# A change to a kernel

A Trainium2 kernel in raw Bass. Each change is traced through the code before it is run; then its result is given, and at the end why.

## The inputs

From the reference program:

~~~python
D_MODEL = 2048
BATCH = 1
SEQ = 256
DEPTH = 1
N_META = 16
BLOCK_Q = 128
D_MIX = D_MODEL
D_ATTN = D_MIX // 2
D_CONV = D_MIX - D_ATTN
ATTN_HEAD_DIM = 128
N_ATTN_HEADS = D_ATTN // ATTN_HEAD_DIM
CONV_GROUP_DIM = 128
N_CONV_GROUPS = D_CONV // CONV_GROUP_DIM
GROUP_DIM = 128
N_GROUPS = D_MIX // GROUP_DIM
CONV_WIDTH = 3
D_FF = -(-8 * D_MODEL // (3 * 256)) * 256
D_IN = 3 * D_ATTN + 3 * D_CONV + N_ATTN_HEADS
EPS = 1e-6
NEG = -1e30
GRID_W = 64
CTX_LEN = 256
MLA_HEADS = 8
MLA_NOPE = 128
MLA_ROPE = 64
MLA_V = 128
MLA_Q_RANK = 512
MLA_KV_RANK = 512
MLA_SCALE = (MLA_NOPE + MLA_ROPE) ** -0.5
ROPE_BASE = 10000.0
NA_HEADS = 4
NA_HEAD_DIM = 128
NA_KH = 8
NA_KW = 16
NA_SCALE = NA_HEAD_DIM ** -0.5
FN_GROUPS = 4
FN_CH = 128
MLA_WIDTH = MLA_HEADS * MLA_V
NA_WIDTH = NA_HEADS * NA_HEAD_DIM
FN_WIDTH = FN_GROUPS * FN_CH
MIX_WIDTH = MLA_WIDTH + NA_WIDTH + FN_WIDTH
IN_SPLITS = (MLA_Q_RANK, MLA_KV_RANK, MLA_ROPE, NA_WIDTH, NA_WIDTH, NA_WIDTH, FN_WIDTH)
def setup_inputs(seed=0):
    out = dict(first_inputs(seed))
    for name, value in second_inputs(seed + 1).items():
        if name != "x":
            out[name + "_2"] = value
    return out
def setup_inputs(seed=0):
    import zlib
    import numpy as np
    out = dict(_drawn_inputs(seed))
    spreads = {}
    factors = {'out_gain': 3.505,
     'norm_ffn': 4.808,
     'final_norm': 2.731,
     'g_attn_2': 8.0,
     'g_ffn_2': 4.315,
     'g_q_2': 8.0,
     'g_kv_2': 8.0,
     'na_rpb_2': 8.0,
     'conv_b_2': 4.97,
     'g_final_2': 2.781}
    for name, (base, spread) in spreads.items():
        noise = np.random.default_rng([zlib.crc32(name.encode()), seed]).standard_normal(out[name].shape)
        drawn = base * np.exp(spread * noise) if base else spread * noise
        out[name] = __import__('jax').numpy.asarray(drawn.astype(out[name].dtype))
    for name, factor in factors.items():
        out[name] = (out[name] * factor).astype(out[name].dtype)
    return out
~~~

## The kernel

This version passes the check below. Parts that the changes do not touch are left out, as marked.

~~~python
from contextlib import ExitStack
import numpy as np
import concourse.bass as bass
from concourse import mybir
F32 = mybir.dt.float32
F32R = mybir.dt.float32r
ALU = mybir.AluOpType
ACT = mybir.ActivationFunctionType
AX_X = mybir.AxisListType.X
P = 128
D = 2048
KT = D // P
# ... lines 13 to 15 left out
HEADS = 8
# ... lines 17 to 22 left out
NA_HEADS = 4
# ... lines 24 to 27 left out
HW = 256
# ... lines 29 to 35 left out
LAST_FIRST = (2, 3, 0, 1)
# ... lines 37 to 61 left out
LAYERS = ([Layer("kv1", 1, 8, 4, x_at=(12, 14, 15, 17, 18, 20, 22, 24, 25, 27, 28, 30)), Layer("f1", 1, 1, 2, tiles=1),
# ... lines 63 to 66 left out
          + [Layer("joint", 2, 2, 4, loop=False, x_at=(0, 1, 2, 3, 4, 4, 5, 5, 6, 6, 7, 7)), Layer("kr", 1, 1, 2, tiles=1),
             Layer("xonly", 3, 2, 4, loop=False, x_at=(0, 2, 4, 6)),
             Layer("vn", 1, 2, 4, tiles=4), Layer("uk", 1, 4, 1), Layer("uq", 1, 6, 1),
             Layer("uv", 1, 4, 1, tiles=4), Layer("out2", 4, 2, 4, loop=False)]
# ... lines 71 to 86 left out
LY = {_l.name: _l for _l in LAYERS}
# ... lines 88 to 111 left out
def build(nc, tokens, ctx_tokens, cols_d, tables1_d, tables2_d, stream, mod_stream, c_rows, na_bias_d, w_fnet_d, out):
    stack = ExitStack()
    with stack:
        def sem(name):
            return stack.enter_context(nc.semaphore(name))
# ... lines 117 to 152 left out
        tmp = at("tmp", [P, 4, HW], F32, o_work)
        sqb = at("sqb", [P, 2, 2, HW], F32, o_work + 4096)
# ... lines 155 to 195 left out
        kn_m = at("kn_m", [P, HEADS, 2 * NX], F32, o + 32768)
        vt_m = at("vt_m", [P, 4, 1024], F32, o + 49152)
# ... lines 198 to 219 left out
        ps = stack.enter_context(nc.psum_tensor("ps", [P, 8, 512], F32))
# ... lines 221 to 234 left out
        first_tokens_in = [sem(f"first_tokens_in{b}") for b in range(2)]
        first_raw_full, first_hi, first_lo, warm_zero = sem("first_raw_full"), sem("first_hi"), sem("first_lo"), sem("warm_zero")
        raw_full = [sem(f"raw_full{s}") for s in range(RING)]
        hi_done = sem("hi_done")
        lo_done = sem("lo_done")
        chunk_used = sem("chunk_used")
        tmp_ready = sem("tmp_ready")
        bank_free = sem("bank_free")
        res_done = sem("res_done")
        wm_full = [sem(f"wm_full{s}") for s in range(2)]
        wm_used = sem("wm_used")
        ctx_dot = sem("ctx_dot")
        mod_done = sem("mod_done")
        gm_done = sem("gm_done")
        sq_ready, sq_added = sem("sq_ready"), sem("sq_added")
        mix_hi, mix_lo, mix_row, k_scaled = sem("mix_hi"), sem("mix_lo"), sem("mix_row"), sem("k_scaled")
        stat_ready, std_ready, inv_ready, rstd_ready = sem("stat_ready"), sem("std_ready"), sem("inv_ready"), sem("rstd_ready")
        sum_sq, sum_added, tile0_done = sem("sum_sq"), sem("sum_added"), sem("tile0_done")
        gsum_step, rstd_copied, qsq_ready, kvsq_ready = sem("gsum_step"), sem("rstd_copied"), sem("qsq_ready"), sem("kvsq_ready")
        csq_ready, csq_added = sem("csq_ready"), sem("csq_added")
        kvsq_added, qsq_added = sem("kvsq_added"), sem("qsq_added")
        cxn_ready, cx_hi, cx_done = sem("cxn_ready"), sem("cx_hi"), sem("cx_done")
        xn_ready, xs_hi, xs_ready = sem("xn_ready"), sem("xs_hi"), sem("xs_ready")
        x_final = sem("x_final")
        hg_ready = sem("hg_ready")
        hu_hi, hu_ready, plain_scaled = sem("hu_hi"), sem("hu_ready"), sem("plain_scaled")
        f_act, f_dve, cq_psum, cq_ready = sem("f_act"), sem("f_dve"), sem("cq_psum"), sem("cq_ready")
        vt_ready, vtok_ready = sem("vt_ready"), sem("vtok_ready")
        s_ready, s_taken, max_ready, exp_ready = sem("s_ready"), sem("s_taken"), sem("max_ready"), sem("exp_ready")
        rsum_ready, p_ready = sem("rsum_ready"), sem("p_ready")
        pt_psum, pt_ready, o_ready, y_ready = sem("pt_psum"), sem("pt_ready"), sem("o_ready"), sem("y_ready")
        conv_u, conv_w0, conv_step, conv_sq = sem("conv_u"), sem("conv_w0"), sem("conv_step"), sem("conv_sq")
        gn_stat, conv_stat, gn_std, gn_r, gn_bc = sem("gn_stat"), sem("conv_stat"), sem("gn_std"), sem("gn_r"), sem("gn_bc")
        gn_y, gn_hi, gn_ready = sem("gn_y"), sem("gn_hi"), sem("gn_ready")
        sg_ready, hv_ready, hid_hi, hid_ready = sem("sg_ready"), sem("hv_ready"), sem("hid_hi"), sem("hid_ready")
        cv_step, pads_zero = sem("cv_step"), sem("pads_zero")
        na_bias_ready = sem("na_bias_ready")
        fn_a, fn_ab, fn_b, fn_sp, fn_c = sem("fn_a"), sem("fn_ab"), sem("fn_b"), sem("fn_sp"), sem("fn_c")
        y2_hi, y2_ready = sem("y2_hi"), sem("y2_ready")
        s2_ready, s2_half, max2_ready, nmax2_ready = sem("s2_ready"), sem("s2_half"), sem("max2_ready"), sem("nmax2_ready")
        s2_bias = sem("s2_bias")
        exp2_ready, rsum2_ready, p2_ready = sem("exp2_ready"), sem("rsum2_ready"), sem("p2_ready")
        pt2_psum, pt2_ready, o2_ready = sem("pt2_psum"), sem("pt2_ready"), sem("o2_ready")
        rot_psum, rot_step, rope_ready, krm_zero = sem("rot_psum"), sem("rot_step"), sem("rope_ready"), sem("krm_zero")
        fin_gained, fin_psum = sem("fin_gained"), sem("fin_psum")
        fin_half = [sem("fin_half0"), sem("fin_half1")]
        out_done = sem("out_done")
        NORMS = {"mix": (N1, KT), "ffn1": (NX, KT), "ctx": (NX, KT), "final1": (NX, KT), "attn2": (NX, KT),
                 "kv": (2 * NX, 4), "q": (NX, 4), "ffn2": (NX, KT), "final2": (NX, KT)}
        NTH = {name: i for i, name in enumerate(NORMS)}
        STAT = {name: NTH[name] - (NTH[name] > NTH["final1"]) for name in NORMS}
        def token_tiles(name):
            n = NORMS[name][0]
            return [(th, min(P, n - th * P)) for th in range(-(-n // P))]
        def token_columns(name):
            whole, rest = divmod(NORMS[name][0], P)
            return [(P, 0, whole)] + ([(rest, whole, whole + 1)] if rest else [])
        def unscaled(n):
            return hu[n // 8][:, n % 8]
        def ffn1_rows(k):
            return xnf[:, 1024 + k % 4 * NX:1024 + k % 4 * NX + NX]
        def ffn1_group(b):
            return xnf[:, 1024:1024 + 4 * NX].rearrange("p (a n) -> p a n", a=4), hs[:, 4 * b:4 * b + 4, 0, :], hs[:, 4 * b:4 * b + 4, 1, :]
        def xn_slots(name):
            return 8 * N1 // NORMS[name][0]
        def xn_tile(name, k):
            n = NORMS[name][0]
            return xnf[:, k % xn_slots(name) * n:k % xn_slots(name) * n + n]
        def tok_std(name):
            return tok[:, 4 * NTH[name]:4 * NTH[name] + 4]
        def tok_inv(name):
            return tok[:, 64 + 4 * NTH[name]:64 + 4 * NTH[name] + 4]
        SPLIT, n_split = {}, 0
        for name in ("ffn1", "attn2", "kv", "q", "ffn2"):
            SPLIT[name] = n_split
            n_split += NORMS[name][1]
        SUMS, ADD0, n_sum, n_add = {}, {}, 0, 0
        for name in ("out1", "dn1c", "out2", "dn2c"):
            SUMS[name], ADD0[name] = n_sum, n_add
            n_sum += LY[name].its * LY[name].halves + 1
            n_add += LY[name].its * LY[name].halves + 1 + (name in FOLDED) + 2 * (name in DIRECT)
        def final_half(ly, it, hf):
            return ly.name in SUMS and it == ly.its - 1 and hf == ly.halves - 1
        def direct(ly, it, hf):
            return ly.name in DIRECT or final_half(ly, it, hf)
        CONCAT, n_concat = {}, 0
# ... lines 321 to 350 left out
        def last_chunk(ly, it, hf):
            return ly.base + (hf + 1) * ly.c - 1 + it * ly.cpi
# ... lines 353 to 446 left out
        def _(act):
            def split_hi(v, slot, turn):
                act.wait_ge(raw_full[slot], 16 * (turn + 1))
                act.wait_ge(chunk_used, v + 1)
                act.activation(hi[:, slot, :], raw[:, slot, :], ACT.Copy).then_inc(hi_done, 1)
            def prepare(ly, it, hf, first=0, last=None):
                for j in range(first, ly.c if last is None else last):
                    a = ahead(ly, it, hf, j)
                    if a is not None:
                        split_hi(*a)
            def second_halves(ly, it, hf, chunk=None):
                act.wait_ge(chunk_used, (last_chunk(ly, it, hf) if chunk is None else chunk) + 5)
                for t in range(2):
                    bank = (2 * hf + t) % 4
                    act.activation(tmp[:, bank, :], ps[:, bank, NX:2 * NX], ACT.Copy).then_inc(tmp_ready, 1)
# ... lines 462 to 470 left out
            def norm_hi(name, dst, shift=None, after=None):
                for k in range(NORMS[name][1]):
                    act.wait_ge(xn_ready, SPLIT[name] + k + 1)
                    if shift is None:
                        act.activation(dst(k), xn_tile(name, k), ACT.Copy).then_inc(xs_hi, 1)
# ... lines 476 to 479 left out
            def first_tile(k):
                act.activation(xs1[:, k, 0, :], h[:, k, :], ACT.Copy, scale=col("norm_mix", k)).then_inc(mix_hi, 1)
# ... lines 482 to 497 left out
            act.wait_ge(chunk_used, 1)
            act.activation(hi[:, 0, 0:CW // 2], raw[:, 0, 0:CW // 2], ACT.Copy).then_inc(first_hi, 1)
# ... lines 500 to 503 left out
            act.activation(hi[:, 0, CW // 2:CW], raw[:, 0, CW // 2:CW], ACT.Copy).then_inc(hi_done, 1)
# ... lines 505 to 513 left out
            def take_plain(hf, chunk):
                act.wait_ge(bank_free, 4 + 2 * hf)
                act.wait_ge(chunk_used, chunk + 5)
                for t in range(2):
                    act.activation(z[:, 2 * hf + t, :], ps[:, (2 * hf + t) % 4, 0:N1], ACT.Copy).then_inc(bank_free, 1)
# ... lines 519 to 530 left out
            take_plain(2, last_chunk(kv, 0, 2))
# ... lines 532 to 537 left out
            take_plain(3, last_chunk(kv, 0, 3))
            prepare(kv, 0, 4, 0, 2)
            act.wait_ge(rstd_ready, NTH["mix"] + 1)
            act.activation(mix_r[:, :], ps[:, 5, 0:N1], ACT.Copy).then_inc(mix_row, 1)
            prepare(kv, 0, 4, 2)
            take_plain(4, last_chunk(kv, 0, 4))
            for hf in range(5, kv.halves):
                prepare(kv, 0, hf)
                take_plain(hf, last_chunk(kv, 0, hf))
# ... lines 547 to 553 left out
            act.activation(pick[0:HEADS, :], ident[0:HEADS, 0:HEADS], ACT.Copy)
            for n in range(16):
                prepare(LY["q1"], 0, n // 4, n % 4, n % 4 + 1)
                if n == 9:
                    act.wait_ge(f_dve, 5)
                    act.activation(flr[0:HEADS, 0, :], fl[0:HEADS, 2, :], ACT.Copy).then_inc(f_act, 1)
                if n % 2 == 0 and n < 12:
# ... lines 561 to 563 left out
                    act.activation(vtok[0:rows, i % 3, 512 * (i // 3):512 * (i // 3) + 512], ps[0:rows, 4 + i % 2, :],
                                   ACT.Copy, scale=tok_inv("mix")[0:rows, i % 3:i % 3 + 1]).then_inc(vtok_ready, 1)
# ... lines 566 to 571 left out
            def normalised(hd):
                for qt in range(2):
                    u = 2 * hd + qt
                    act.wait_ge(rsum_ready, u + 1)
                    act.activation(p1[:, hd % 2, qt, :], p1[:, hd % 2, qt, :], ACT.Copy, scale=att[:, 2, u:u + 1])\
                       .then_inc(p_ready, 1)
            def take_pt(hd):
                act.wait_ge(pt_psum, hd + 1)
                act.activation(pt1[:, 0:2, :], ps[:, 6, :].rearrange("p (k n) -> p k n", k=2), ACT.Copy)
                act.activation(pt1[0:NM, 2, :], ps[0:NM, 7, 0:NX], ACT.Copy).then_inc(pt_ready, 1)
            def take_y(hd):
                act.wait_ge(o_ready, hd + 1)
                act.activation(z[:, 16 + hd, NM:N1], ps[:, 7, NX:2 * NX], ACT.Copy)
# ... lines 585 to 587 left out
            def conv_first(hf):
                kind, g = conv_half(hf)
                if kind == "u":
                    act.wait_ge(conv_u, g + 1)
                    act.activation(z[:, 40 + g, 0:NX], z[:, 32 + g, NM - 2:N1 - 2], ACT.Copy, scale=col("conv1", g)).then_inc(conv_w0, 1)
# ... lines 593 to 601 left out
            def gn_high(b):
                act.wait_ge(gn_y, 4 * b + 4)
                out_ = ysh[:, 4 * b:4 * b + 4, 0, :] if b < 2 else ysc[:, 4 * b - 8:4 * b - 4, 0, :]
                act.activation(out_, gx[:, b % 2 * 4:b % 2 * 4 + 4, :], ACT.Copy).then_inc(gn_hi, 1)
# ... lines 606 to 634 left out
            def plain_hi(n):
                act.activation(unscaled(n)[:, 0, :], hx[:, n, :], ACT.Copy, scale=col("norm_ffn", n)).then_inc(hu_hi, 1)
            def gained(n):
                act.activation(hg[:, n, :], hx[:, n, :], ACT.Copy, scale=gm[:, 2, n:n + 1]).then_inc(hg_ready, 1)
            def final_gained(n):
                act.activation(hg_final[:, n, :], hx[:, n, :], ACT.Copy, scale=col("g_final", n)).then_inc(fin_gained, 1)
# ... lines 641 to 696 left out
            def ffn1_hi(b):
                act.wait_ge(xn_ready, 4 * b + 4)
                rows, part_hi, _ = ffn1_group(b)
                act.activation(part_hi, rows, ACT.Copy).then_inc(xs_hi, 4)
            def gated(ly, gate_src, gate_step, before_last=None):
                part = ly.name == "up1s"
                def body(it):
# ... lines 704 to 724 left out
                    for t in range(2):
                        n = HID[ly.name] + it * 2 + t
                        act.wait_ge(hv_ready, n + 1)
                        act.activation(hid[:, bass.ds(it * 2 + t + ly.tile0, 1), 0, :].rearrange("p a n -> p (a n)"), hv[:, t, :],
                                       ACT.Copy).then_inc(hid_hi, 1)
# ... lines 730 to 792 left out
            def latents(it, hf):
                if (it, hf) == (0, 1):
                    token_std("kv")
                if (it, hf) == (1, 0):
                    act.wait_ge(rstd_ready, NTH["kv"] + 1)
                    act.activation(rstd[:, :], ps[:, 6, :], ACT.Copy).then_inc(rstd_copied, 1)
# ... lines 799 to 803 left out
                if (it, hf) == (2, 0):
                    act.wait_ge(rstd_ready, NTH["q"] + 1)
                    act.activation(rstd_q, ps[:, 5, 0:NX], ACT.Copy).then_inc(rstd_copied, 1)
            residual(LY["xonly"], after_first=latents)
            def exps2(first, hd, scale, local):
                for qt in range(2):
                    u = 2 * (first + hd) + qt
                    if local:
                        act.wait_ge(s2_ready, u + 1)
                        act.activation(p2[:, hd % 2, qt, NX:2 * NX], ps[:, score_bank2(hd, qt, local), NX:2 * NX], ACT.Copy,
                                       scale=scale).then_inc(s2_half, 1)
                for qt in range(2):
                    u = 2 * (first + hd) + qt
                    act.wait_ge(nmax2_ready, u + 1)
                    src = p2[:, hd % 2, qt, :] if local else ps[:, score_bank2(hd, qt, local), :]
                    act.activation(p2[:, hd % 2, qt, :], src, ACT.Exp, bias=att[:, 0, u % 16:u % 16 + 1],
                                   scale=1.0 if local else scale,
                                   accum_out=att[:, 1, u % 16:u % 16 + 1]).then_inc(exp2_ready, 1)
            def take_pt2(n):
                act.wait_ge(pt2_psum, n + 1)
                if n >= 1:
                    act.wait_ge(o2_ready, n)
                for qt in range(2):
                    ins = act.activation(pt2[:, :, qt * P:qt * P + P],
                                         ps[:, 6 + qt, :].rearrange("p (k n) -> p k n", k=4), ACT.Copy)
                ins.then_inc(pt2_ready, 1)
            def take_y2(first, hd, local):
                act.wait_ge(o2_ready, first + hd + 1)
                y = ysb[:, hd, 0, :] if local else ysa[:, hd, 0, :]
                act.activation(y, ps[:, mix_bank2(hd, local), 0:NX], ACT.Copy).then_inc(y2_hi, 1)
            def latent_hi(name, src, dst):
                for k in range(4):
                    act.wait_ge(xn_ready, SPLIT[name] + k + 1)
                    act.activation(dst[:, k, 0, :], src[:, k, :], ACT.Copy).then_inc(xs_hi, 1)
            ly = LY["vn"]
            prepare(ly, 0, 0)
            prepare(ly, 0, 1, 0, 1)
            exps2(0, 0, NA_SCALE, True)
            prepare(ly, 0, 1, 1, 2)
            latent_hi("kv", zj, ckvs)
            prepare(ly, 0, 1, 2)
            for hd in range(NA_HEADS):
                take_pt2(hd)
                if hd >= 1:
                    prepare(LY["uk"], 0, hd - 1)
                if hd + 1 < NA_HEADS:
                    exps2(0, hd + 1, NA_SCALE, True)
# ... lines 851 to 857 stand in the diff
            def fourier_y(g):
                act.wait_ge(fn_c, g + 1)
                act.activation(ysb[:, 4 + g, 0, :], ps[:, 7, 0:NX], ACT.Copy).then_inc(y2_hi, 1)
            for hf in range(LY["uq"].halves):
                second_halves(LY["uq"], 0, hf)
                if hf in (2, 4):
                    fourier_y(hf // 2 - 1)
                if hf in (0, 2, 4):
                    fourier_ab(hf // 2)
# ... lines 867 to 877 stand in the diff
            for hd in range(2, HEADS):
                exps2(NA_HEADS, hd, MLA_SCALE, False)
                take_y2(NA_HEADS, hd - 2, False)
                take_pt2(NA_HEADS + hd - 1)
            take_y2(NA_HEADS, HEADS - 2, False)
            take_pt2(NA_HEADS + HEADS - 1)
            take_y2(NA_HEADS, HEADS - 1, False)
            load_sqrt()
            act.wait_ge(gm_done, 4)
            residual(LY["out2"], sums=True)
            token_std("ffn2")
            prepare(LY["out2"], LY["out2"].its - 1, 1, 3)
            act.wait_ge(mod_done, 1 + MOD_TILES)
            def ffn2_hi(first, tiles):
                for k in range(first, first + tiles):
                    act.wait_ge(xn_ready, SPLIT["ffn2"] + k + 1)
                    act.activation(hs[:, k, 0, :], hg[:, k, :], ACT.Identity, bias=mod[:, M_SHIFT2 + k:M_SHIFT2 + k + 1]).then_inc(xs_hi, 1)
            ly = LY["up2s"]
            ffn2_hi(0, 8)
            prepare(ly, 0, 0, 0, 2)
            ffn2_hi(8, 4)
            prepare(ly, 0, 0, 2, 3)
            ffn2_hi(12, 4)
            prepare(ly, 0, 0, 3)
            prepare(ly, 0, 1, 0, 2)
            second_halves(ly, 0, 0, ly.base + 6)
            prepare(ly, 0, 1, 2, 3)
            second_halves(ly, 0, 1)
            prepare(ly, 0, 1, 3)
            for t in range(2):
                act.wait_ge(cv_step, 5 + t)
                act.activation(sg[:, t, :], cv[:, t, 2, :], ACT.Silu).then_inc(sg_ready, 1)
            for t in range(2):
                act.wait_ge(hv_ready, HID["up2s"] + t + 1)
                act.activation(hid[:, t, 0, :], hv[:, t, :], ACT.Copy).then_inc(hid_hi, 1)
            for part in "abc":
                ly = LY["up2" + part]
                gated(ly, lambda t: cv[:, t, 2, :],
                      lambda it, t, ly=ly: (cv_step, (HID[ly.name] - HID["up2s"]) * 6 + it * 12 + 5 + t))
                if part == "c":
# ... lines 918 to 921 left out
            for q in range(4):
                act.wait_ge(fin_psum, q + 1)
                act.activation(y_final[:, 0, q * 4 * P:q * 4 * P + 4 * P], ps[:, OUT_BANKS[q][0], :], ACT.Copy,
                               scale=tok_inv("final2")[:, 0:1]).then_inc(fin_half[0], 1)
        @block.tensor
        def _(pe):
# ... lines 928 to 931 left out
            def wide(ly, it, hf, xs, x_ready=None, width=HW, after_chunk=None):
# ... lines 933 to 936 left out
            def wide_chunk(ly, it, hf, j, xs, x_ready=None, width=HW, banks_ready=None, turn=None):
# ... lines 938 to 958 left out
                ins.then_inc(chunk_used, 1)
            def piece(ly, it, hf, j, n, xs, x_ready=None, width=HW, first_bank=None, turn=None, col0=0, used=True,
# ... lines 961 to 984 left out
                if used:
                    ins.then_inc(chunk_used, 1)
            def triple(ly, it, hf, n, xs, x_ready=None, width=HW, first_bank=None):
                for j in range(ly.c):
                    piece(ly, it, hf, j, n, xs, x_ready, width, first_bank)
            def by_token(ly, hf, xs, banks, order=None, after_first=None):
                for j in range(ly.c):
                    slot = weights(ly, 0, hf, j)
                    for t, bank in enumerate(banks):
                        for k in range(4):
                            kt = 4 * (j if order is None else order[j]) + k
                            w = slice(k * HW, k * HW + HW)
                            x_hi, x_lo = xs(kt, t)
                            acc_ = ps[:, bank, 0:HW]
# ... lines 999 to 1002 left out
                    ins.then_inc(chunk_used, 1)
# ... lines 1004 to 1041 left out
            def first_piece():
                pe.wait_ge(bank_free, 2)
                for part in range(2):
# ... lines 1045 to 1048 left out
                    for t in range(2):
                        for kt in (2 * part, 2 * part + 1):
                            pe.wait_ge(mix_lo, kt + 1)
                            w = slice(kt * HW + t * P, kt * HW + t * P + P)
# ... lines 1053 to 1056 left out
                ins.then_inc(chunk_used, 1)
# ... lines 1058 to 1267 left out
                for hf in range(ly.halves):
                    wide(ly, it, hf, lambda kt: (hs2[:, 0, kt, :, :], hs2[:, 0, kt, 0, :]))
                    latents(it, hf)
            def tokens_of(kt, t):
                x = hs2[:, t // 2, kt, :, (t % 2) * P:(t % 2) * P + P]
                return x[:, 0, :], x[:, 1, :]
            def scores2(first, hd, terms_of, local):
                for qt in range(2):
                    u = 2 * (first + hd) + qt
                    if hd >= 2 or hd >= 1 and local:
                        pe.wait_ge(exp2_ready, u - 1 if local else u - 3)
                    terms = terms_of(hd, qt)
                    for i, (q, k) in enumerate(terms):
                        ins = pe.matmul(ps[:, score_bank2(hd, qt, local), :], q, k, start=i == 0, stop=i == len(terms) - 1)
                    ins.then_inc(s2_ready, 1)
            def transposed2(n, hd):
                pe.wait_ge(p2_ready, 2 * n + 2)
                if n >= 1:
                    pe.wait_ge(pt2_ready, n)
                for qt in range(2):
                    for kt in range(4):
                        ins = pe.transpose(ps[:, 6 + qt, kt * P:kt * P + P],
                                           p2[:, hd % 2, qt, kt * P:kt * P + P], ident)
                ins.then_inc(pt2_psum, 1)
            def mix2(first, hd, values, y0, local):
                pe.wait_ge(pt2_ready, first + hd + 1)
                if hd >= 2:
                    pe.wait_ge(y2_ready, y0 + hd - 1)
                for kt in range(4):
                    ins = pe.matmul(ps[:, mix_bank2(hd, local), 0:NX], values[:, kt, hd * P:hd * P + P], pt2[:, kt, :],
                                    start=kt == 0, stop=kt == 3)
                ins.then_inc(o2_ready, 1)
            def local_scores(hd):
                scores2(0, hd, lambda hd, qt: [(zx[:, 4 + hd, qt * P:qt * P + P], zj[:, 4 + hd, :])], True)
            def first_scores():
                pe.wait_ge(bank_free, LY["vn"].tbase + 4 + 4)
                local_scores(0)
            pe.wait_ge(rstd_copied, 2)
            by_token(LY["vn"], 0, tokens_of, range(4, 8))
            pe.wait_ge(bank_free, LY["vn"].tbase + 4)
            by_token(LY["vn"], 1, tokens_of, range(4), LAST_FIRST, first_scores)
            def keys(hd):
                pe.wait_ge(bank_free, LY["uk"].tbase + 2 * hd + 4)
                triple(LY["uk"], 0, hd, 2 * NX, lambda kt: (ckvs[:, kt, 0, :], ckvs[:, kt, 1, :]),
                       lambda kt: (xs_ready, SPLIT["kv"] + kt + 1), first_bank=2)
            for hd in range(NA_HEADS):
                transposed2(hd, hd)
                if hd + 1 < NA_HEADS:
                    local_scores(hd + 1)
                    if hd == 0:
                        pe.wait_ge(bank_free, LY["uk"].tbase + 4)
                    mix2(0, hd, vn, 0, True)
                keys(hd)
            mix2(0, NA_HEADS - 1, vn, 0, True)
            def fourier_features(g):
                if g >= 1:
                    pe.wait_ge(fn_ab, g)
                for lt in range(2):
                    ins = pe.matmul(ps[:, 4 + lt, 0:2 * P], zx[:, 8 + g, lt * P:lt * P + P], tab("dft_c"),
                                    start=True, stop=True)
                ins.then_inc(fn_a, 1)
            def fourier_tokens(g):
                pe.wait_ge(fn_ab, g + 1)
                if g >= 1:
                    pe.wait_ge(fn_sp, g)
                n = 0
                for part, table in ((0, dft_lc), (1, dft_ls)):
                    for lt in range(2):
                        ins = pe.matmul(ps[:, 6, 0:NX], ab[:, g % 2, lt, part * P:part * P + P], table[:, lt, :],
                                        start=n == 0, stop=n == 3)
                        n += 1
                ins.then_inc(fn_b, 1)
            def fourier_out(g):
                pe.wait_ge(fn_sp, g + 1)
                if g >= 1:
                    pe.wait_ge(y2_ready, NA_HEADS + g)
                pe.matmul(ps[:, 7, 0:NX], wfn[:, g, :], sp[:, g % 2, :], start=True, stop=True).then_inc(fn_c, 1)
            def queries(hf):
                wide(LY["uq"], 0, hf, pair_of(cqs), lambda kt: (xs_ready, SPLIT["q"] + kt + 1))
            def rotations():
                pe.wait_ge(bank_free, LY["uq"].tbase + 4 + 4)
                pe.wait_ge(y2_ready, NA_HEADS + 2)
                for j in range(4):
                    pe.matmul(ps[:, 4 + j // 2, (j % 2) * NX:(j % 2) * NX + NX], tab("swap"), qr_m[:, j, :],
                              start=True, stop=True)
                pe.matmul(ps[:, 7, 0:NX], tab("swap"), kr[:, 0:NX], start=True, stop=True).then_inc(rot_psum, 1)
            def values(g):
                pe.wait_ge(bank_free, LY["uv"].tbase + 4 * g + 4)
                by_token(LY["uv"], g, lambda kt, t: (ckvs[:, kt, 0, t * P:t * P + P], ckvs[:, kt, 1, t * P:t * P + P]), range(4))
            pe.wait_ge(late_in, 160)
            pe.wait_ge(y2_ready, NA_HEADS - 1)
            queries(0)
            pe.wait_ge(y2_ready, NA_HEADS)
            fourier_features(0)
            queries(1)
            fourier_tokens(0)
            queries(2)
            fourier_out(0)
            fourier_features(1)
            queries(3)
            fourier_tokens(1)
            queries(4)
            fourier_out(1)
            fourier_features(2)
            queries(5)
            fourier_tokens(2)
            rotations()
            values(0)
            pe.wait_ge(rot_step, 3)
            fourier_out(2)
            fourier_features(3)
            values(1)
            fourier_tokens(3)
            values(2)
            fourier_out(3)
            def latent_scores(hd):
                scores2(NA_HEADS, hd, lambda hd, qt: [(qn_m[:, hd, qt * P:qt * P + P], kn_m[:, hd, :]),
                                                      (qr_m[:, hd // 2, qt * P:qt * P + P], krm[hd % 2][:, :])], False)
            def latent_mix(hd):
                mix2(NA_HEADS, hd, vt_m, FN_GROUPS + NA_HEADS, False)
            def mixed(kt):
                y = ysb[:, kt] if kt < 8 else ysa[:, kt - 8]
                return y[:, :, :], y[:, 0, :]
            def out_chunk(j):
                wide_chunk(LY["out2"], 0, 0, j, mixed, lambda kt: (y2_ready, kt + 1),
                           banks_ready=lambda t: (y2_ready, FN_GROUPS + NA_HEADS + HEADS - 3 + t))
            pe.wait_ge(rope_ready, 6)
            latent_scores(0)
            values(3)
            pe.wait_ge(y2_ready, FN_GROUPS + NA_HEADS)
            transposed2(NA_HEADS, 0)
            pe.wait_ge(bank_free, LY["out2"].tbase + 2)
            latent_scores(1)
            latent_scores(2)
            pe.wait_ge(bank_free, LY["out2"].tbase + 4)
            latent_mix(0)
            for hd in range(1, HEADS):
                transposed2(NA_HEADS + hd, hd)
                if hd + 2 < HEADS:
                    latent_scores(hd + 2)
                else:
                    out_chunk(hd + 2 - HEADS)
                latent_mix(hd)
            for j in (2, 3):
                out_chunk(j)
            ly = LY["out2"]
            for it in range(ly.its):
                for hf in range(ly.halves):
                    if final_half(ly, it, hf):
                        triple(ly, it, hf, NX, lambda kt: (mixed(kt)[0][:, 0, :], mixed(kt)[0][:, 1, :]))
                    elif (it, hf) != (0, 0):
                        wide(ly, it, hf, mixed)
            def bridge(n):
                for _ in range(n):
                    pe.matmul(ps[:, 6, 0:NX], ident, tabs[:, 0:NX], start=True, stop=True)
            residual_stats("out2", "ffn2")
            bridge(2)
            spread("ffn2", 5)
            bridge(4)
            for turn, (hf, j) in enumerate(KV_ORDER):
                wide_chunk(LY["up2s"], 0, hf, j, pair_of(hs), (lambda kt: (xs_ready, SPLIT["ffn2"] + kt + 1)) if hf == 0 else None,
                           turn=turn)
            for part in "abc":
                gated_part("2", part, SPLIT["ffn2"])
                down_part("2", part)
            def by_token_final(first, tiles):
                for k in range(first, first + tiles):
                    pe.wait_ge(fin_gained, k + 1)
                    for th in range(2):
                        ins = pe.transpose(ps[:, OUT_BANKS[k // 4][th], k % 4 * P:k % 4 * P + P],
                                           hg_final[:, k, th * P:th * P + P], ident)
                    if k % 4 == 3:
                        ins.then_inc(fin_psum, 1)
            def first_final():
                pe.wait_ge(bank_free, LY["dn2c"].tbase + LY["dn2c"].its * LY["dn2c"].tpi + 2)
                by_token_final(0, 2)
            residual_stats("dn2c", "final2", before_last=first_final)
# ... lines 1445 to 1450 left out
        def _(dve):
# ... lines 1452 to 1488 left out
            def prepare(ly, it, hf, first=0, last=None):
                for j in range(first, ly.c if last is None else last):
                    a = ahead(ly, it, hf, j)
                    if a is not None:
                        split_lo(a[0], a[1])
                    for m, (where, _, _) in enumerate(ly.dots):
                        if where == hf * ly.c + j:
                            mod_dot(ly, it, m)
# ... lines 1497 to 1532 left out
            dve.memset(att[:, 1, :], 0.0).then_inc(chunk_used, RING)
# ... lines 1534 to 1597 left out
            dve.wait_ge(chunk_used, last_chunk(LY["f1"], 0, 0) + 5)
# ... lines 1599 to 1615 left out
            for hf in range(ly.halves):
# ... lines 1617 to 1628 left out
                dve.wait_ge(chunk_used, last_chunk(ly, 0, hf) + 5)
# ... lines 1630 to 1632 left out
            def conv_input(hf):
# ... lines 1634 to 1636 left out
                dve.wait_ge(chunk_used, last_chunk(LY["conv1"], 0, hf) + 5)
# ... lines 1638 to 1653 left out
            def conv_output(hf):
                g = conv_half(hf)[1]
                dve.wait_ge(chunk_used, last_chunk(LY["conv1"], 0, hf) + 5)
# ... lines 1657 to 1728 left out
            def residual(ly, gate=None, sums=False, gsums=False, before=None, after=None, finish=None, free=None):
                halves = ly.its * ly.halves
                def add_direct(it, hf, last):
                    if final_half(ly, it, hf):
                        dve.wait_ge(tile0_done, list(SUMS).index(ly.name) + 1)
                    else:
                        dve.wait_ge(chunk_used, last + 5)
                    for t in range(2):
                        if t == 1:
                            dve.wait_ge(chunk_used, last + 5)
# ... lines 1739 to 1762 left out
                def body(it):
                    for hf in range(ly.halves):
# ... lines 1765 to 1781 left out
                        if final_half(ly, it, hf):
                            if ly.name in FOLDED:
                                fold_sums()
                            add_direct(it, hf, last_chunk(ly, it, hf))
# ... lines 1786 to 1794 left out
                        if ly.name in DIRECT:
                            add_direct(it, hf, last_chunk(ly, it, hf))
# ... lines 1797 to 1984 left out
            def straight(ly, dst, n):
                def body(it):
                    for hf in range(ly.halves):
# ... lines 1988 to 1993 left out
                        dve.wait_ge(chunk_used, last_chunk(ly, it, hf) + 5)
# ... lines 1995 to 2054 left out
                           .then_inc(nmax2_ready, 1)
                    else:
                        dve.wait_ge(max2_ready, 2 * hd + qt + 1)
                        dve.tensor_scalar(att[:, 0, u % 16:u % 16 + 1], att[:, 2, u % 16:u % 16 + 1], scale, None, ALU.mult)\
                           .then_inc(nmax2_ready, 1)
            def normalised2(first, hd):
                for qt in range(2):
                    u = 2 * (first + hd) + qt
                    dve.wait_ge(exp2_ready, u + 1)
                    dve.reciprocal(att[:, 2, u % 16:u % 16 + 1], att[:, 1, u % 16:u % 16 + 1]).then_inc(rsum2_ready, 1)
                for qt in range(2):
                    u = 2 * (first + hd) + qt
                    dve.wait_ge(rsum2_ready, u + 1)
                    dve.tensor_scalar(p2[:, hd % 2, qt, :], p2[:, hd % 2, qt, :], att[:, 2, u % 16:u % 16 + 1], None, ALU.mult)\
                       .then_inc(p2_ready, 1)
            def rest(hd, y0, local):
                y = ysb[:, hd] if local else ysa[:, hd]
                dve.wait_ge(y2_hi, y0 + hd + 1)
                dve.tensor_tensor(y[:, 1, :], ps[:, mix_bank2(hd, local), 0:NX], y[:, 0, :].bitcast(F32), ALU.subtract)\
                   .then_inc(y2_ready, 1)
            ly = LY["vn"]
            def take_values(hf):
                dve.wait_ge(chunk_used, last_chunk(ly, 0, hf) + 5)
                for t in range(4):
                    dve.tensor_copy(vn[:, t, hf * HW:hf * HW + HW], ps[:, 4 * (1 - hf) + t, 0:HW]).then_inc(bank_free, 1)
            prepare(ly, 0, 0, 0, 1)
            window = tab("na_mask").rearrange("p (a n) -> p a n", a=1).to_broadcast([P, 32, 64])
            flat = na[:, :, :, :].rearrange("p h q (a n) -> p (h q a) n", n=64)
            dve.wait_ge(late_in, 160)
            dve.tensor_tensor(flat, flat, window, ALU.add).then_inc(na_bias_ready, 1)
            prepare(ly, 0, 0, 1, 3)
            take_values(0)
            prepare(ly, 0, 0, 3)
            prepare(ly, 0, 1, 0, 1)
            dve.wait_ge(na_bias_ready, 1)
            peaks(0, 0, NA_SCALE, True)
            normalised2(0, 0)
            prepare(ly, 0, 1, 1, 3)
            latent_lo("kv", zj, ckvs)
            take_values(1)
# ... lines 2095 to 2102 stand in the diff
                    normalised2(0, hd + 1)
                    rest(hd, 0, True)
                if hd == 2:
                    latent_lo("q", zx, cqs)
                take_keys(hd)
                if hd + 1 < NA_HEADS:
                    prepare(LY["uk"], 0, hd)
            rest(NA_HEADS - 1, 0, True)
            prepare(LY["uk"], 0, NA_HEADS - 1)
            def fourier_y(g):
                dve.wait_ge(y2_hi, NA_HEADS + g + 1)
                dve.tensor_tensor(ysb[:, 4 + g, 1, :], ps[:, 7, 0:NX], ysb[:, 4 + g, 0, :].bitcast(F32), ALU.subtract)\
                   .then_inc(y2_ready, 1)
            def fourier_sp(g):
                dve.wait_ge(fn_b, g + 1)
                if g >= 2:
                    dve.wait_ge(fn_c, g - 1)
                dve.tensor_copy(sp[:, g % 2, :], ps[:, 6, 0:NX]).then_inc(fn_sp, 1)
            for hf in range(LY["uq"].halves):
                if hf in (2, 4):
                    fourier_sp(hf // 2 - 1)
                for t in range(2):
                    add_half(LY["uq"], 0, hf, t, qr_m[:, 2 * hf + t, :] if hf < 2 else qn_m[:, 2 * hf - 4 + t, :])
                if hf in (2, 4):
                    fourier_y(hf // 2 - 1)
                prepare(LY["uq"], 0, hf)
            fourier_sp(2)
            for half in range(2):
                dve.memset(krm[half][:, :], 0.0).then_inc(krm_zero, 1)
            cos = tab("cos")
            sin = tab("sin")
            cos4 = cos.rearrange("p (a n) -> p a n", a=1).to_broadcast([P, 4, NX])
            sin2 = sin.rearrange("p (a n) -> p a n", a=1).to_broadcast([P, 2, NX])
            dve.wait_ge(rot_psum, 1)
            dve.wait_ge(bank_free, LY["uq"].tbase + 4 + 12)
            for j in range(2):
                dve.tensor_tensor(rot[:, 1, 2 * j:2 * j + 2, :], ps[:, 4 + j, :].rearrange("p (a n) -> p a n", a=2), sin2,
                                  ALU.mult).then_inc(rot_step, 1)
            dve.tensor_tensor(tmp[:, 1, :], ps[:, 7, 0:NX], sin, ALU.mult).then_inc(rot_step, 1)
            dve.tensor_tensor(rot[:, 0, :, :], qr_m[:, :, :], cos4, ALU.mult).then_inc(rot_step, 1)
            dve.tensor_tensor(tmp[:, 0, :], kr[:, 0:NX], cos, ALU.mult).then_inc(rot_step, 1)
            dve.wait_ge(rot_step, 4)
            dve.tensor_tensor(qr_m[:, :, :], rot[:, 0, :, :], rot[:, 1, :, :], ALU.add).then_inc(rope_ready, 1)
            dve.wait_ge(rot_step, 5)
            dve.wait_ge(krm_zero, 2)
            for half, rows in ((0, slice(0, 64)), (1, slice(64, 128))):
                dve.tensor_tensor(krm[half][rows, 0:NX], tmp[rows, 0, :], tmp[rows, 1, :], ALU.add).then_inc(rope_ready, 1)
                dve.tensor_copy(krm[half][rows, NX:2 * NX], kr[rows, NX:2 * NX]).then_inc(rope_ready, 1)
            dve.wait_ge(rope_ready, 5)
# ... lines 2152 to 2158 stand in the diff
            prepare(LY["uv"], 0, 0)
            take_latent_values(1)
            fourier_sp(3)
            prepare(LY["uv"], 0, 1)
            take_latent_values(2)
            prepare(LY["uv"], 0, 2)
            fourier_y(3)
            peaks(NA_HEADS, 0, MLA_SCALE, False)
            normalised2(NA_HEADS, 0)
            take_latent_values(3)
            prepare(LY["uv"], 0, 3)
            for hd in range(1, HEADS):
                peaks(NA_HEADS, hd, MLA_SCALE, False)
                normalised2(NA_HEADS, hd)
                if hd >= 2:
                    rest(hd - 2, FN_GROUPS + NA_HEADS, False)
            for hd in (HEADS - 2, HEADS - 1):
                rest(hd, FN_GROUPS + NA_HEADS, False)
            residual(LY["out2"], gate=M_GATE1, sums=True, free=(y2_ready, FN_GROUPS + NA_HEADS + HEADS))
            dve.memset(pad[:, :, 0:1], 0.0).then_inc(pads_zero, 1)
            dve.memset(pad[:, :, NX + 1:NX + 2], 0.0).then_inc(pads_zero, 1)
            token_inv("ffn2")
            def ffn2_scaled(first, tiles):
                rs = ps[:, 5, 0:NX].rearrange("p (a n) -> p a n", a=1).to_broadcast([P, tiles, NX])
                dve.wait_ge(hg_ready, first + tiles)
                dve.tensor_tensor(hg[:, first:first + tiles, :], hg[:, first:first + tiles, :], rs, ALU.mult)\
                   .then_inc(xn_ready, tiles)
            def ffn2_lo(k):
                dve.wait_ge(xs_hi, SPLIT["ffn2"] + k + 1)
                dve.scalar_tensor_tensor(hs[:, k, 1, :], hg[:, k, :], mod[:, M_SHIFT2 + k:M_SHIFT2 + k + 1],
                                         hs[:, k, 0, :].bitcast(F32), ALU.add, ALU.subtract).then_inc(xs_ready, 1)
            dve.wait_ge(rstd_ready, NTH["ffn2"] + 1)
            dve.wait_ge(xs_ready, SPLIT["ffn2"])
            ffn2_scaled(0, 1)
            ffn2_scaled(1, 1)
            ffn2_lo(0)
            ffn2_scaled(2, 2)
            for k in range(1, 4):
                ffn2_lo(k)
            ffn2_scaled(4, 4)
# ... lines 2199 to 2291 left out
def kernel(**inputs):
# ... lines 2293 to 2324 left out
    w_vn = np.concatenate([w_vn[:4], w_vn[[4 + j for j in LAST_FIRST]]])
    ffn2 = feed_forward(up2[:, :F], up2[:, F:], a["w_down_2"][0])
    ffn2[0] = np.concatenate([ffn2[0][[4 * hf + j for hf, j in KV_ORDER]], ffn2[0][8:]])
    w_out2 = chunks(a["w_out_2"][0]).reshape(-1, 4, P, CW)[:, list(LAST_FIRST)].reshape(-1, P, CW)
# ... lines 2329 to 2381 left out
~~~

## The check

Each version is built for the chip and then run in the instruction-level simulator with its race detector on. The run must end, and the outputs must be finite and agree with the reference within bounds. A version can fail by a data race, a semaphore race, a deadlock, NaN or inf, wrong values, a read of memory that it has not written, or a refusal by the build. The simulator fills memory that was never written with NaN and refuses most reads of bytes that still belong to an earlier tile.

## Change 1, to the kernel above

~~~diff
--- before.py
+++ after.py
@@ -851,7 +851,13 @@
                 take_y2(0, hd, True)
                 if hd == 2:
                     latent_hi("q", zx, cqs)
+                act.wait_ge(chunk_used, last_chunk(LY["uk"], 0, hd) + 5)
+                act.activation(kn_m[:, 2 * hd + 1, :], ps[:, 3, :], ACT.Copy).then_inc(bank_free, 1)
             prepare(LY["uk"], 0, NA_HEADS - 1)
+            def take_latent_values(g):
+                act.wait_ge(chunk_used, last_chunk(LY["uv"], 0, g) + 5)
+                for t in LAST_FIRST[2:]:
+                    act.activation(vt_m[:, t, g * HW:g * HW + HW], ps[:, t, 0:HW], ACT.Copy).then_inc(bank_free, 1)
             def fourier_ab(g):
                 act.wait_ge(fn_a, g + 1)
                 act.activation(ab[:, g % 2, :, :], ps[:, 4:6, 0:2 * P], ACT.Copy).then_inc(fn_ab, 1)
@@ -867,11 +873,12 @@
                 prepare(LY["uq"], 0, hf)
             fourier_y(2)
             fourier_ab(3)
-            prepare(LY["uv"], 0, 0)
-            prepare(LY["uv"], 0, 1)
-            prepare(LY["uv"], 0, 2)
+            for g in range(3):
+                take_latent_values(g)
+                prepare(LY["uv"], 0, g)
             fourier_y(3)
             exps2(NA_HEADS, 0, MLA_SCALE, False)
+            take_latent_values(3)
             prepare(LY["uv"], 0, 3)
             take_pt2(NA_HEADS)
             exps2(NA_HEADS, 1, MLA_SCALE, False)
@@ -2095,8 +2102,7 @@
             prepare(ly, 0, 1, 3)
             def take_keys(hd):
                 dve.wait_ge(chunk_used, last_chunk(LY["uk"], 0, hd) + 5)
-                for t in range(2):
-                    dve.tensor_copy(kn_m[:, 2 * hd + t, :], ps[:, 2 + t, :]).then_inc(bank_free, 1)
+                dve.tensor_copy(kn_m[:, 2 * hd, :], ps[:, 2, :]).then_inc(bank_free, 1)
             for hd in range(NA_HEADS):
                 if hd + 1 < NA_HEADS:
                     peaks(0, hd + 1, NA_SCALE, True)
@@ -2152,7 +2158,7 @@
             dve.memset(att[:, 1, :], 0.0).then_inc(rope_ready, 1)
             def take_latent_values(g):
                 dve.wait_ge(chunk_used, last_chunk(LY["uv"], 0, g) + 5)
-                for t in LAST_FIRST:
+                for t in LAST_FIRST[:2]:
                     dve.tensor_copy(vt_m[:, t, g * HW:g * HW + HW], ps[:, t, 0:HW]).then_inc(bank_free, 1)
             take_latent_values(0)
             fourier_y(2)
~~~

### Trace

1. The diff, hunk by hunk.
 - ACT, uk loop: after `take_y2(0, hd, True)` ACT waits `chunk_used` and copies PSUM bank 3 to `kn_m[:, 2*hd+1]`, with one `bank_free` increment.
 - ACT, new `take_latent_values(g)`: banks `LAST_FIRST[2:]` to `vt_m`, one `bank_free` increment each.
 - ACT, before `fourier_y(3)`: the three uv prepares become a loop of take and prepare. `take_latent_values(3)` follows `exps2(NA_HEADS, 0, ...)`.
 - DVE `take_keys`: only bank 2 to `kn_m[:, 2*hd]`, one increment.
 - DVE `take_latent_values`: only `LAST_FIRST[:2]`.

2. Operands and coverage. `LAST_FIRST = (2, 3, 0, 1)`, so DVE keeps t = 2, 3 and ACT takes t = 0, 1. Each group of uv still gets four copies and four increments, and each uk head still gets two. Bank 2+t goes to head 2*hd+t as before. Destinations are SBUF `[P, 4, 1024]` and `[P, 8, 512]` in F32, sources F32 PSUM. ScalarE may read PSUM, and the two engines read different banks, so no bank conflict arises between them. Values are unchanged.

3. Can the new ACT wait in the uk loop deadlock? At hd = 0 PE issues `transposed2`, `local_scores(1)`, `mix2(0)`, `keys(0)`. ACT has already issued `take_pt2(0)` and `exps2(0, 1, ...)`, and `take_y2` needs `o2_ready` 1 from `mix2(0)`. `keys(0)` then needs `bank_free` uk.tbase+4, supplied by DVE's `take_values(1)` before its loop. At hd = 2 `latent_hi("q")` precedes the wait. At hd = 3 PE runs `keys(3)` and then `mix2(0, 3)`; ACT waits for `o2_ready` 4 first and for the keys second. `keys(3)` needs uk.tbase+10, which is three heads at two increments, all issued earlier on both engines. The printed waits form no cycle.

4. Does sharing the counter harm the uk heads? `keys(hd)` waits for `LY["uk"].tbase + 2 * hd + 4`. For hd = 1 that is tbase+6, above tbase+4 by exactly both increments of head 0. Neither engine can increment for head 1 before `keys(1)` raises `chunk_used`. Whichever engine is first, the wait needs both, and it closes.

5. Moving to uq: uq.tbase is uk.tbase+8. The lines of `wide` that hold its bank waits are left out. On the printed side, `pe.wait_ge(y2_ready, NA_HEADS)` comes before `queries(1)`; the fourth `y2_ready` increment is `rest(NA_HEADS - 1, 0, True)`, issued by DVE after `take_keys(3)` on a strict FIFO. DVE's bank 2 copy is thus ordered. Whether bank 3 is covered per tile depends on the hidden lines, so no finding is taken here.

6. Are the `kn_m` bytes written by ACT seen by PE at `latent_scores`? `values(0)` waits for `LY["uv"].tbase + 4`, the total of every earlier increment, ACT's included. It precedes `latent_scores(0)`, so this closes.

7. uv, groups 0 to 2. `values(g)` waits for `LY["uv"].tbase + 4 * g + 4`. For g = 1 that is tbase+8: all four increments of group 0, two from each engine. Again the full total is needed, and both engines' copies follow the same `chunk_used`. ACT's order, take, prepare, take, prepare, take, prepare, `fourier_y(3)`, agrees with PE's `values(0)`, `fourier_out(2)`, `values(1)`, `fourier_tokens(3)`, `values(2)`, `fourier_out(3)`: ACT's earlier `fourier_ab(3)` is what delays its take of group 0, and PE reaches `fourier_features(3)` before `values(1)`. However, `fourier_ab(3)` needs `fn_a` 4, issued after `fourier_out(2)`, which needs `fn_sp` 3 and `y2_ready` 6, neither resting on ACT's uv takes. No cycle.

8. uv, group 3, is waited on differently. PE runs `values(3)`, `transposed2(NA_HEADS, 0)`, then `pe.wait_ge(bank_free, LY["out2"].tbase + 2)`, `latent_scores(1)`, `latent_scores(2)`, and only then `pe.wait_ge(bank_free, LY["out2"].tbase + 4)` before `latent_mix(0)`. With uv at 4 halves of 4 tiles, out2.tbase is uv.tbase+16, so after groups 0 to 2 the count is out2.tbase and group 3 lifts it to +4. The wait for +2 is a partial count.

9. What did +2 mean? Before, DVE alone incremented in the order t = 2, 3, 0, 1, so +2 said that banks 2 and 3 had been read. Now four increments from two queues can make it: ACT's t = 0, 1, or DVE's t = 2, 3, or one of each.

10. Which banks does `latent_scores(1)` write? `score_bank2` is left out. `scores2` waits for `exp2_ready` from two heads back only for hd >= 2, so head 1 uses a pair other than head 0's. `latent_scores(0)` is issued before `values(3)` writes banks 0 to 3, and `transposed2` holds 6 and 7, which leaves 4 and 5 for head 0. Head 1 therefore sits in banks 0 to 3, and since only t = 2, 3 were free at +2 in the passing version, it is banks 2 and 3.

11. Does another wait put DVE's group 3 copies before that point? `transposed2(NA_HEADS, 0)` waits for `p2_ready` 10, from `normalised2(NA_HEADS, 0)`, which DVE issues before `take_latent_values(3)`. The wait for `pt2_ready` is from an earlier head, and `y2_ready` 8 is `fourier_y(3)`, earlier still. Nothing covers the copies.

12. Is the bad order likely? ACT issues `take_latent_values(3)` straight after the head 0 exponentials. DVE, once those finish, still has two reciprocals and two 512-column multiplies before its copies. ACT's two increments can bring the count to +2 alone, and PE may then write banks 2 and 3 while DVE has yet to read them. The PSUM page of the Trainium skill says such accesses by two engines are not arbitrated.

13. Weighing. Capacity, legality, values and deadlock closed. The open fault is `bank_free` at out2.tbase+2: unordered increments of ACT and DVE can meet the same wait. The data race on banks 2 and 3 follows from it, after the wait has passed. The forecast is a semaphore race reported at the wait, with the bank race second.

Verdict before the run: it fails with a semaphore race (chance of passing: 4 in 100).

### Result

The version failed with a semaphore race.

~~~text
SemaphoreRace: PE (I-12179) waits for semaphore $124 bank_free >= 268, which can be met by DVE (I-17305) (incremented it to 267), DVE (I-17306) (incremented it to 268) and also by Activation (I-3646) (incremented it to 269), Activation (I-3647) (incremented it to 270): on hardware the wait may pass after either.
~~~

## Trying a fix

Steps 8 to 13 found this: 268 is `LY["out2"].tbase + 2`, 267 and 268 are DVE's group 3 copies, and 269 and 270 are Activation's. PE needs all four before `latent_scores(1)`. The `uq` bank waits were left open in step 5, so the patch also waits for the full count before `queries(0)`.

~~~diff
--- before.py
+++ after.py
@@ -1364,4 +1364,5 @@
             pe.wait_ge(late_in, 160)
             pe.wait_ge(y2_ready, NA_HEADS - 1)
+            pe.wait_ge(bank_free, LY["uq"].tbase + 4)
             queries(0)
             pe.wait_ge(y2_ready, NA_HEADS)
@@ -1404,5 +1405,5 @@
             pe.wait_ge(y2_ready, FN_GROUPS + NA_HEADS)
             transposed2(NA_HEADS, 0)
-            pe.wait_ge(bank_free, LY["out2"].tbase + 2)
+            pe.wait_ge(bank_free, LY["out2"].tbase + 4)
             latent_scores(1)
             latent_scores(2)
~~~

At 270 both engines have finished group 3, so their order no longer matters. None of those copies waits for head 1's scores, so the stronger wait closes no cycle. The wait before `queries(0)` likewise takes the full total of the `uk` copies, all of which depend only on work PE has already issued. The remaining risk is a hidden partial wait or an aliased buffer whose earlier reader orders DVE but not ACT. Chance of passing: 86 in 100.

The patched version passed the check.

The run confirms that both waits close without a race or deadlock; the patched version was not run on a chip. The patch cures the fault with more order than the data need. `latent_scores(1)` likely needs only DVE's copies of banks 2 and 3, but on this shared counter only the full count shows that they are done. `latent_scores(1)` and `latent_scores(2)` therefore also wait for the copies of banks 0 and 1. The hunk before `queries(0)` guesses at `wide`'s left-out lines and is not proven.

## Why change 1 failed

Where an increment that a wait for at least a count did not count could also meet it, the wait is safe only if that increment is ordered after the wait, or after the increments that it counted. In the failing run the wait for 268 counted DVE's two increments, and nothing orders Activation's two after that wait or after DVE's increments. Before the change DVE gave all four increments of group 3 in the order of `LAST_FIRST`, so the first two meant that banks 2 and 3 had been copied.

A chip would likely be harmed. With ACT first (not run), PE could write score banks that DVE still reads, and the PSUM page says the hardware does not arbitrate.

The trace in hindsight. The forecast was right. Steps 8 and 9 decided it, and both hold. Step 12's order, ACT alone reaching the partial count, is not run; in the failing run DVE came first. Step 10 infers banks 2 and 3 with `score_bank2` left out, so it is likely, not shown. Step 5 left bank 3 open for uq because `wide` is left out; the failing run went past the uq waits without the patched version's wait before `queries(0)`, and its report is of the later wait for 268. The second fault, the bank race, is closed in the patched version, where PE waits for both engines' group 3 copies before `latent_scores(1)`.

To carry over. When copies that increment one semaphore are split between two engines, look for waits on part of the group's count: a wait for the full count still needs both engines, but a partial one no longer says which banks are free, unless something else orders the increments of the two engines.
